# A change to a kernel

A Trainium2 kernel in Tile for eight cores. Each change is traced through the code before it is run; then its result is given, and at the end why.

## The inputs

From the reference program:

~~~python
D_MODEL = 1024
BATCH = 1
SEQ = 512
DEPTH = 1
D_CONV = D_MODEL // 2
CONV_W = 3
D_RWKV = D_MODEL // 2
HEAD_SIZE = 64
N_HEADS = D_RWKV // HEAD_SIZE
DECAY_LORA = 64
ICLR_LORA = 64
GATE_LORA = 128
GN_EPS = 64e-5
D_FF = 2816
RMS_EPS = 1e-6
COLS_A = 3 * D_CONV
COLS_B = 3 * D_RWKV + DECAY_LORA + ICLR_LORA + GATE_LORA
COLS_G = 2 * D_MODEL
COLS_IN = COLS_A + COLS_B + COLS_G
SPLIT_B = [D_RWKV, 2 * D_RWKV, 3 * D_RWKV, 3 * D_RWKV + DECAY_LORA, 3 * D_RWKV + DECAY_LORA + ICLR_LORA]
kernel_name = "hybrid_shortconv_rwkv7_macaron"
_first_inputs = setup_float32
_narrow_inputs = setup_float32
~~~

The reference program's inputs, by name, type and shape, before any split over the cores:

~~~text
x: bfloat16 [1, 512, 1024]
ffn1_norm: bfloat16 [1, 1024]
ffn1_w_gate: bfloat16 [1, 1024, 2816]
ffn1_w_up: bfloat16 [1, 1024, 2816]
ffn1_w_down: bfloat16 [1, 2816, 1024]
mix_norm: bfloat16 [1, 1024]
w_in: bfloat16 [1, 1024, 5376]
conv_w: bfloat16 [1, 3, 512]
w_out_a: bfloat16 [1, 512, 1024]
mu_b: bfloat16 [1, 1792]
w0: bfloat16 [1, 512]
w_decay_up: bfloat16 [1, 64, 512]
a0: bfloat16 [1, 512]
w_iclr_up: bfloat16 [1, 64, 512]
w_gate_up: bfloat16 [1, 128, 512]
k_k: bfloat16 [1, 512]
k_a: bfloat16 [1, 512]
r_k: bfloat16 [1, 8, 64]
ln_x_w: bfloat16 [1, 512]
ln_x_b: bfloat16 [1, 512]
w_out_b: bfloat16 [1, 512, 1024]
w_o: bfloat16 [1, 1024, 1024]
ffn2_norm: bfloat16 [1, 1024]
ffn2_w_gate: bfloat16 [1, 1024, 2816]
ffn2_w_up: bfloat16 [1, 1024, 2816]
ffn2_w_down: bfloat16 [1, 2816, 1024]
final_norm: bfloat16 [1024]
~~~

## The kernel

This version passes the check below. Parts that the changes do not touch are left out, as marked.

~~~python
import numpy as np
import ml_dtypes
import concourse.bass as bass
from concourse import mybir
F32 = mybir.dt.float32
BF = mybir.dt.bfloat16
I32 = mybir.dt.int32
ACT = mybir.ActivationFunctionType
ALU = mybir.AluOpType
C8 = ("core_a", "core_b", "hbm")
GROUPS = [list(range(8))]
T = 512
HW = 256
PW = HW + 4
NH = 2
CC = float(0.5 * np.exp(-0.5) * 64)
ECC = float(np.exp(CC))
ET = mybir.EngineType
EMC = float(np.exp(-CC))
LSC = float(0.5 * np.exp(-0.5))
def input_shard_spec():
    col = (None, None, C8)
    v1 = (None, C8)
    return {
        "ffn1_w_gate": col, "ffn1_w_up": col, "ffn1_w_down": (None, C8, None),
        "ffn2_w_gate": col, "ffn2_w_up": col, "ffn2_w_down": (None, C8, None),
        "mix_norm": v1, "ffn2_norm": v1, "final_norm": (C8,),
        "conv_w": col, "w_out_a": col, "w_out_b": col, "w_o": col,
        "w0": v1, "a0": v1, "k_k": v1, "k_a": v1, "ln_x_w": v1, "ln_x_b": v1,
        "w_decay_up": col, "w_iclr_up": col, "w_gate_up": col,
        "r_k": (None, C8, None),
    }
# ... lines 33 to 35 left out
    same = lambda b: (s // b) == (t // b)
# ... lines 37 to 47 left out
def kernel(tc, ins, outs):
    nc = tc.nc
    out = outs[0]
    V, S, P, G, SP = nc.vector, nc.scalar, nc.tensor, nc.gpsimd, nc.sync
    cdram = nc.inline_tensor(consts(), name="cmats")
    with tc.sbuf_pool(name="w", bufs=1) as wp, \
# ... lines 54 to 58 left out
        def sb(shape, dt, name):
            return wp.tile(shape, dt, name=name)
        xg1 = sb([128, 8, T], BF, "xg1")
        cm = sb([128, 9, 128], BF, "cm")
        prm = sb([128, 32], BF, "prm")
        pf = sb([128, 32], F32, "pf")
# ... lines 65 to 67 left out
        win = sb([128, 8, 7, 128], BF, "win")
# ... lines 69 to 76 left out
        rcv = {(s, h): sb([128, 8, PW if s in "1x" else HW], BF, f"rcv{s}{h}") for s in "1ymx" for h in range(NH)}
# ... lines 78 to 81 left out
        def col(ap):
            return ap.rearrange("(p o) -> p o", o=1)
        def load_x(h):
            SP.dma_start(out=xin[h], in_=ins["x"][0, h * HW:(h + 1) * HW, :].rearrange("(a p) d -> p a d", p=128))
        def load_gu(f, k0, k1):
            for (t_, n) in ((wg, "_w_gate"), (wu, "_w_up")):
                SP.dma_start(out=t_[:, k0:k1, :],
                             in_=ins[f + n][0, k0 * 128:k1 * 128, :].rearrange("(k p) c -> p k c", p=128))
        def load_down(f):
            SP.dma_start(out=wd[:, 0:2, :], in_=ins[f + "_w_down"][0, 0:256, :].rearrange("(k p) c -> p k c", p=128))
            SP.dma_start(out=wd[0:96, 2, :], in_=ins[f + "_w_down"][0, 256:352, :])
# ... lines 93 to 106 left out
        def sm_(n):
            for _ in range(n):
                if smalls:
                    smalls.pop(0)()
        SP.dma_start(out=cm[:, 0, :], in_=cdram[:, 0, :])
        load_x(0)
        SP.dma_start(out=prm[:, 0:8], in_=ins["ffn1_norm"][0].rearrange("(k p) -> p k", p=128))
# ... lines 114 to 119 left out
        SP.dma_start(out=xown[:], in_=ins["x"][0, :, bass.ds(pid * 128, 128)].rearrange("(a p) d -> p a d", p=128))
        SP.dma_start(out=prm[:, 23:24], in_=col(ins["mix_norm"][0]))
        win_s = ins["w_in"][0].rearrange("(k p) c -> p k c", p=128)
        SP.dma_start(out=win[:, :, 3:5, :].rearrange("p k a b -> p k (a b)"), in_=win_s[:, :, 3072:3328])
# ... lines 124 to 130 left out
        SP.dma_start(out=cm[:, 1:9, :], in_=cdram[:, 1:9, :])
        def load_late():
            for j in range(2):
                SP.dma_start(out=win[:, :, 5 + j, :], in_=win_s[:, :, bass.ds(pid * 128 + 3328 + 1024 * j, 128)])
            SP.dma_start(out=wab[0:64], in_=ins["w_out_b"][0].rearrange("(r p) c -> p r c", p=64))
            SP.dma_start(out=wab[64:128], in_=ins["w_out_a"][0].rearrange("(r p) c -> p r c", p=64))
            SP.dma_start(out=wo[:], in_=ins["w_o"][0].rearrange("(k p) c -> p k c", p=128))
        ident = cm[:, 0, :]
# ... lines 139 to 170 left out
        with tc.collective(replica_groups=GROUPS, shared_outs=shared_outs, sems=nsem) as cc:
            sems = list(cc.sems)
            def rs_(s, h):
                sem = sems.pop()
                inc = cc.remote_dma_broadcast_einops(a2a[s, h], part[h][:], remote_sem=sem,
                                                     rearrange="R p S f -> S p R f")
                cc.wait_inc(sem, inc, acquire=[a2a[s, h]], acquire_for_writing=[part[h][:]])
            def rs_sum(s, h):
                ps = px.tile([128, 512], F32, name="xx")
                for r in range(8):
                    P.matmul(ps[:, 0:HW], lhsT=ident, rhs=a2a[s, h][:, r, :], start=(r == 0), stop=(r == 7))
                return ps[:, 0:HW]
            def ag_(s, h):
                sem = sems.pop()
                inc = cc.remote_dma_broadcast_einops(rcv[s, h][:], snd[s, h][:], remote_sem=sem,
                                                     repeat="R p f -> S p R f")
                cc.wait_inc(sem, inc, acquire=[rcv[s, h][:]])
            def ev(i, o, a):
                if i % 2:
                    V.tensor_copy(o, a)
                else:
                    S.copy(o, a)
            def rsqrt(xs, name, fill=()):
                fill = list(fill)
                def gap():
                    if fill:
                        fill.pop(0)()
                n, w = xs.shape
                def t_(shape, dt, nm):
                    return wp.tile(shape, dt, name=f"{name}_{nm}")
                it = t_([n, w], I32, "i")
                V.tensor_scalar(it[:], xs.bitcast(I32), 1, None, ALU.logical_shift_right)
                hx = t_([n, w], F32, "h")
                V.tensor_scalar(hx[:], xs, -0.5, None, ALU.mult)
                gap()
                y = t_([n, w], I32, "s")
                V.tensor_scalar(y[:], it[:], -1, 0x5F3759DF, ALU.mult, ALU.add)
                y = y[:].bitcast(F32)
                for i in range(2):
                    gap()
                    t = [t_([n, 1], F32, f"t{i}{c}") for c in range(w)]
                    y2 = t_([n, w], F32, f"y{i}")
                    for c in range(w):
                        yc = y[:, c:c + 1]
                        V.scalar_tensor_tensor(t[c][:], yc, hx[:, c:c + 1], yc, ALU.mult, ALU.mult)
                    gap()
                    for c in range(w):
                        V.scalar_tensor_tensor(y2[:, c:c + 1], t[c][:], 1.5, y[:, c:c + 1], ALU.add, ALU.mult)
                    y = y2[:]
                while fill:
                    gap()
                return y
            def spread(rs, n, name):
                ps = px.tile([128, 512], F32, name="xx")
                for a in range(2):
                    bc = tp.tile([128, 128], F32, name="bc")
                    S.activation(bc[:, 0:n], onf[:, 0:n], ACT.Copy, scale=rs[:, a:a + 1])
                    P.matmul(ps[0:n, a * 128:(a + 1) * 128], lhsT=bc[:, 0:n], rhs=idf[:], start=True, stop=True)
                if name is None:
                    return ps[0:n, 0:HW]
                o = wp.tile([n, HW], F32, name=name)
                S.copy(o[:], ps[0:n, 0:HW])
                return o
            MW = (128, 128, 96)
            def ffn(f, s, h, xgf, getrs, gate_first=False):
                hb = sb([128, 3, HW], BF, f"hb{h}")
                pss = [None] * 3
                def mm(m, i, kr):
                    w = (wg, wu)[i]
                    for k in kr:
                        P.matmul(pss[m][i][0:MW[m], 0:HW], lhsT=w[:, k, m * 128:m * 128 + MW[m]], rhs=xgf(k),
                                 start=(k == 0), stop=(k == 7))
                t2s = [None] * 3
                def gate_evac(m):
                    mw = MW[m]
                    rs = getrs()
                    gs = tp.tile([128, HW], F32, name="gs")
                    V.tensor_tensor(gs[0:mw], pss[m][0][0:mw, 0:HW], rs[0:mw], ALU.mult)
                    th = tp.tile([128, HW], F32, name="th")
                    S.activation(th[0:mw], gs[0:mw], ACT.Tanh, scale=0.5)
                    gr = tp.tile([128, HW], F32, name="gr")
                    V.tensor_tensor(gr[0:mw], gs[0:mw], rs[0:mw], ALU.mult)
                    t2s[m] = (th, gr)
                def gates_first(ms=range(3)):
                    for m in ms:
                        pss[m] = [pb.tile([128, 512], F32, name="sm"), None]
                    for kr in ((range(0, 4), range(4, 8)) if gate_first == "half" else (range(8),)):
                        for m in ms:
                            mm(m, 0, kr)
                def up(m):
                    mw = MW[m]
                    if not gate_first:
                        pss[m] = [pa.tile([128, 512], F32, name="gu"), None]
                        mm(m, 0, range(8))
                    gate_evac(m)
                    pss[m][1] = pa.tile([128, 512], F32, name="gu")
                    mm(m, 1, range(8))
                    th, gr = t2s[m]
                    V.scalar_tensor_tensor(gr[0:mw], th[0:mw], 1.0, gr[0:mw], ALU.add, ALU.mult)
                    V.tensor_tensor(hb[0:mw, m, :], gr[0:mw], pss[m][1][0:mw, 0:HW], ALU.mult)
                def down(j2):
                    ps = pa.tile([128, 2, HW], F32, name="gu")
                    for i in range(2):
                        j = 2 * j2 + i
                        for m in range(3):
                            P.matmul(ps[:, i, :], lhsT=wd[0:MW[m], m, j * 128:(j + 1) * 128], rhs=hb[0:MW[m], m, :],
                                     start=(m == 0), stop=(m == 2))
                    ev(j2, part[h][:, 2 * j2:2 * j2 + 2, :], ps[:])
                    if j2 == 3:
                        rs_(s, h)
                us = [lambda m=m: up(m) for m in range(3)]
                ds = [lambda j=j: down(j) for j in range(4)]
                return gates_first, us, ds
            def send_x(s, h, xf, gcol):
                t = snd[s, h]
                sq = tp.tile([128, HW], BF, name="sq")
                S.activation(sq[:], xf, ACT.Square)
                V.tensor_scalar(t[:, 0:HW], xf, gcol, None, ALU.mult)
                def second():
                    ps = px.tile([128, 512], F32, name="xx")
                    for a in range(2):
                        P.matmul(ps[:, a:a + 1], lhsT=sq[:, a * 128:(a + 1) * 128], rhs=ones[:, 0:1], start=True, stop=True)
                    V.tensor_copy(t[:, HW:HW + 2], ps[:, 0:2])
                    V.tensor_tensor(t[:, HW + 2:PW], ps[:, 0:2], t[:, HW:HW + 2], ALU.subtract)
                    ag_(s, h)
                return second
            toks = {}
            first = {}
            def recv_tok(s, h, fill=()):
                ss = wp.tile([128, 2], F32, name=f"ssum{s}{h}")
                first[s, h] = V.tensor_reduce(ss[:], rcv[s, h][:, :, HW:PW].rearrange("p r (b a) -> p a r b", b=2),
                                mybir.AxisListType.XY, ALU.add)
                se = wp.tile([128, 2], F32, name=f"sse{s}{h}")
                V.tensor_scalar(se[:], ss[:], 1.0 / 1024, 1e-6, ALU.mult, ALU.add)
                return rsqrt(se[:], f"rt{s}{h}", fill)
            def recv_rs(s, h):
                return spread(recv_tok(s, h), 128, f"rs{s}{h}")
            x0 = sb([128, T], F32, "x0")
            def own_x(h):
                pst = px.tile([128, 512], BF, name="xx")
                for a in range(2):
                    P.transpose(pst[:, a * 128:(a + 1) * 128], xown[:, 2 * h + a, :], ident)
                S.copy(x0[:, h * HW:(h + 1) * HW], pst[:, 0:HW])
            def post(s, h, key, gcol):
                hs = slice(h * HW, (h + 1) * HW)
                V.scalar_tensor_tensor(x0[:, hs], rs_sum(s, h), 0.25, x0[:, hs], ALU.mult, ALU.add)
                return send_x(key, h, x0[:, hs], gcol)
            rsx = {}
            def lazy(key, fn):
                def get():
                    if key not in rsx:
                        rsx[key] = fn()
                    return rsx[key]
                return get
            def xsq(h):
                ssx = wp.tile([128, 2], F32, name=f"ssx{h}")
                for a in range(2):
                    sqx = tp.tile([128, 1024], BF, name="of")
                    S.activation(sqx[:], xin[h][:, a, :], ACT.Square, accum_out=ssx[:, a:a + 1])
                sex = wp.tile([128, 2], F32, name=f"sex{h}")
                return ssx, sex
            def xrs(h, st2):
                ssx, sex = st2
                V.tensor_scalar(sex[:], ssx[:], 1.0 / 1024, 1e-6, ALU.mult, ALU.add)
                return rsqrt(sex[:], f"rt0{h}")
            def xtr(h, k2):
                pst = pb.tile([128, 2, HW], BF, name="sm")
                for i in range(2):
                    for a in range(2):
                        k = 2 * k2 + i
                        P.transpose(pst[:, i, a * 128:(a + 1) * 128], xin[h][:, a, k * 128:(k + 1) * 128], ident)
                for i in range(2):
                    k = 2 * k2 + i
                    o = xg1[:, k, h * HW:(h + 1) * HW]
                    if i == 1 and h == 1:
                        S.activation(o, pst[:, i, :], ACT.Copy, scale=pf[:, k:k + 1])
                    else:
                        V.tensor_scalar(o, pst[:, i, :], pf[:, k:k + 1], None, ALU.mult)
            pbuf = [sb([128, 2 + T], BF, f"pbuf{j}") for j in range(5)]
            cubuf = sb([128, 2 + T], BF, "cubuf")
# ... lines 351 to 355 left out
            st["S"] = zst
            qtzs = [sb([64, 2, 384], BF, f"qtz{h}") for h in range(NH)]
            for t_ in qtzs:
                V.memset(t_[:], 0.0)
            gates = {}
            def win_unit(h, j, pool=None):
                o = 2 + h * HW
                if pool is pb:
                    ps = pb.tile([128, 2, HW], F32, name="sm")
                else:
                    ps = pa.tile([128, 2, HW], F32, name="gu")
                for k in range(8):
                    P.matmul(ps[:, 0, :], lhsT=win[:, k, j, :], rhs=rcv["1", h][:, k, 0:HW], start=(k == 0), stop=(k == 7))
                rs = lazy(("1", h), lambda: spread(toks["1", h], 128, f"rs1{h}"))()
                if j < 5:
                    V.tensor_tensor(pbuf[j][:, o:o + HW], ps[:, 0, :], rs[:], ALU.mult)
                else:
                    gs = tp.tile([128, HW], F32, name="gg")
                    V.tensor_tensor(gs[:], ps[:, 0, :], rs[:], ALU.mult)
                    gt = sb([128, HW], F32, f"gt{j}{h}")
                    S.activation(gt[:], gs[:], ACT.Tanh, scale=0.5)
                    gates[j, h] = gt
            def conv_stage(h):
                o = 2 + h * HW
                u = slice(64, 128)
                G.tensor_tensor(cubuf[u, o:o + HW], pbuf[1][u, o:o + HW], pbuf[2][u, o:o + HW], ALU.mult)
                t = [kp_.tile([128, HW], F32, name=f"cv{w}") for w in range(2)]
                for w in range(3):
                    G.tensor_scalar(t[min(w, 1)][u], cubuf[u, o - 2 + w:o - 2 + w + HW], pf[u, 20 + w:21 + w], None, ALU.mult)
                    if w:
                        G.tensor_tensor(t[0][u], t[0][u], t[1][u], ALU.add)
                G.tensor_tensor(snd["y", h][u, :], t[0][u], pbuf[0][u, o:o + HW], ALU.mult)
            def kt_(shape, dt, name):
                return kp_.tile(shape, dt, name=name)
            def tb(n, name, dt=BF, w=HW):
                return kp_.tile([n, w], dt, name=name)
            def mixp(j, n, h):
                o = 2 + h * HW
                ps = pa.tile([128, 2, HW], F32, name="gu")
                P.matmul(ps[0:n, 0, :], lhsT=dg[0:n, j, 1, 0:n], rhs=pbuf[j][0:n, o:o + HW], start=True, stop=False)
                P.matmul(ps[0:n, 0, :], lhsT=dg[0:n, j, 0, 0:n], rhs=pbuf[j][0:n, o - 1:o - 1 + HW], start=False, stop=True)
                return ps[:, 0, :]
            def mix(j, n, h, name):
                ps = mixp(j, n, h)
                m = kt_([128, HW], BF, f"{name}{h}")
                S.copy(m[0:n], ps[0:n])
                return m
            id64 = cm[0:64, 0, 0:64]
            inv_in, tts_out = {}, {}
            def inverse(hs):
                pairs = [(h, a) for h in hs for a in range(2)]
                NM = {(h, a): inv_in[h][0][a] for h, a in pairs}
                NO = {(h, a): inv_in[h][1][a] for h, a in pairs}
                q1, q2, tt, y1 = {}, {}, {}, {}
                for p in pairs:
                    n = f"{p[0]}{p[1]}"
                    ps = pb.tile([128, 2, 128], F32, name="sm")
                    P.matmul(ps[:, 0], lhsT=NM[p][:, 1, :], rhs=NM[p][:, 0, :], start=True, stop=True)
                    P.matmul(ps[:, 1], lhsT=NM[p][:, 0, :], rhs=NM[p][:, 1, :], start=True, stop=True)
                    q1[p] = kt_([128, 2, 2, 128], BF, f"q1{n}")
                    V.tensor_tensor(q1[p][:, :, 1, :], NM[p][:], cm[:, 0:1, :].broadcast_to([128, 2, 128]), ALU.add)
                    S.copy(q1[p][:, :, 0, :], ps[:])
                yield
                for p in pairs:
                    n = f"{p[0]}{p[1]}"
                    ps = pb.tile([128, 2, 2, 128], F32, name="sm")
                    P.matmul(ps[:, 0], lhsT=q1[p][:, 1, 0, :], rhs=q1[p][:, 0], start=True, stop=True)
                    P.matmul(ps[:, 1], lhsT=q1[p][:, 0, 0, :], rhs=q1[p][:, 1], start=True, stop=True)
                    q2[p] = kt_([128, 2, 2, 128], BF, f"q2{n}")
                    S.copy(q2[p][:, :, 0, :], ps[:, :, 0, :])
                    V.tensor_tensor(q2[p][:, :, 1, :], ps[:, :, 1, :], q1[p][:, :, 1, :], ALU.add)
                yield
                for p in pairs:
                    n = f"{p[0]}{p[1]}"
                    ps = pb.tile([128, 2, 128], F32, name="sm")
                    P.matmul(ps[:, 0], lhsT=q2[p][:, 1, 0, :], rhs=q2[p][:, 0, 1, :], start=True, stop=True)
                    P.matmul(ps[:, 1], lhsT=ident, rhs=q2[p][:, 1, 1, :], start=True, stop=False)
                    P.matmul(ps[:, 1], lhsT=q2[p][:, 0, 0, :], rhs=q2[p][:, 1, 1, :], start=False, stop=True)
                    tt[p] = kt_([128, 2, 128], BF, f"tn{n}1")
                    V.tensor_tensor(tt[p][:, 0, :], ps[:, 0], q2[p][:, 0, 1, :], ALU.add)
                    S.copy(tt[p][:, 1, :], ps[:, 1])
                for j in range(3):
                    yield
                    for i, p in enumerate(pairs):
                        ps = pb.tile([128, 512], F32, name="sm")
                        P.matmul(ps[:, 0:128], lhsT=NO[p][:, j, :], rhs=tt[p][:, 0, :], start=True, stop=True)
                        y1[p] = kt_([128, 128], BF, f"y1{p[0]}{p[1]}")
                        if i % 2 == 0:
                            S.copy(y1[p][:], ps[:, 0:128])
                        else:
                            V.tensor_copy(y1[p][:], ps[:, 0:128])
                    yield
                    for i, p in enumerate(pairs):
                        t, y = tt[p], y1[p]
                        ps = pb.tile([128, 2, 128], F32, name="sm")
                        if j < 2:
                            P.matmul(ps[:, 0], lhsT=t[:, 1, :], rhs=y[:], start=True, stop=True)
                        P.matmul(ps[:, 1], lhsT=ident, rhs=t[:, 1, :], start=True, stop=False)
                        P.matmul(ps[:, 1], lhsT=y[:], rhs=t[:, 1, :], start=False, stop=True)
                        t2 = kt_([128, 2, 128], BF, f"tn{p[0]}{p[1]}{j % 2}")
                        if j < 2:
                            V.tensor_tensor(t2[:, 0, :], ps[:, 0], t[:, 0, :], ALU.add)
                        if j == 2 and i % 2 == 1:
                            V.tensor_copy(t2[:, 1, :], ps[:, 1])
                        else:
                            S.copy(t2[:, 1, :], ps[:, 1])
                        tt[p] = t2
                for h in hs:
                    tts_out[h] = [tt[h, a] for a in range(2)]
                yield
            def wkv(h):
                L = slice(0, 64)
                kps = mixp(1, 64, h)
                ksq = tb(64, "ksq")
                S.activation(ksq[:], kps[L], ACT.Square, scale=pf[L, 15:16])
                k_ = kt_([64, HW], BF, f"mk{h}")
                S.copy(k_[:], kps[L])
                yield
                lps = mixp(3, 128, h)
                th = tb(64, "thw")
                S.activation(th[:], lps[0:64], ACT.Tanh)
                lo = tb(128, "mlo")
                V.tensor_copy(lo[64:128], lps[64:128])
                nps = px.tile([128, 512], F32, name="xx")
                for a in range(2):
                    P.matmul(nps[:, a:a + 1], lhsT=ksq[:, a * 128:(a + 1) * 128], rhs=ones[0:64, 0:1], start=True, stop=True)
                kse = wp.tile([128, 2], F32, name=f"kse{h}")
                V.tensor_scalar(kse[:], nps[:, 0:2], 1e-24, None, ALU.max)
                kkr = tb(64, "kkr")
                rt = rsqrt(kse[:], f"rnt{h}",
                           [lambda: V.tensor_scalar(kkr[:], k_[L], pf[L, 15:16], None, ALU.mult)])
                yield
                zps = pb.tile([128, 512], F32, name="sm")
                P.matmul(zps[0:64, 0:HW], lhsT=wlo[0:64, :], rhs=th[:], start=True, stop=True)
                aps = pb.tile([128, 512], F32, name="sm")
# ... lines 491 to 514 left out
                AR = kt_([64, 2, 2, 128], BF, f"AR{h}")
# ... lines 516 to 534 left out
                for a in range(2):
                    sc = pb.tile([128, 4, 128], F32, name="sm")
                    nn = pb.tile([128, 512], F32, name="sm")
# ... lines 538 to 540 left out
                    NM = kt_([128, 2, 128], BF, f"NM{a}{h}")
                    V.tensor_tensor(NM[:, 0, :], nn[:, 0:128], cm[:, 8, :], ALU.mult)
                    V.tensor_tensor(NM[:, 1, :], sc[:, 0, :], cm[:, 4, :], ALU.mult)
                    ES = kt_([128, 4, 128], BF, f"ES{a}{h}")
# ... lines 545 to 550 left out
                for a in range(2):
                    NO = kt_([128, 3, 128], BF, f"NO{a}{h}")
# ... lines 553 to 560 left out
                tps = pa.tile([128, 2, 4, 64], BF, name="gu")
# ... lines 562 to 571 left out
                def bonus():
# ... lines 573 to 579 left out
                    bg = pa.tile([128, 2, HW], F32, name="gu")
# ... lines 581 to 583 left out
                    V.tensor_tensor(bv[:], bg[0:64, 0, :], v_[L], ALU.mult)
                    A1 = kt_([64, HW], F32, f"A1{h}")
                    V.tensor_scalar(A1[:], bg[0:64, 1, :], pf[L, 17:18], None, ALU.mult)
                    B1 = kt_([64, HW], F32, f"B1{h}")
                    V.scalar_tensor_tensor(B1[:], bv[:], pf[L, 18:19], bg[0:64, 1, :], ALU.add, ALU.mult)
                    h_["A1"], h_["B1"] = A1, B1
                bonus()
                yield
                aps = pa.tile([128, 2, HW], F32, name="gu")
                for a in range(2):
                    P.matmul(aps[:, a, 0:64], lhsT=A3s[a][:, 1, :], rhs=tok[:, a, 4, :], start=True, stop=True)
                S.copy(tok[:, :, 1, :], aps[:, :, 0:64])
                yield
                tts = tts_out[h]
                wxp = [pb.tile([128, 512], F32, name="sm") for _ in range(2)]
                wx = kt_([128, 2, 2, 64], BF, f"wx{h}")
                for a in range(2):
                    P.matmul(wxp[a][:, 0:128], lhsT=tts[a][:, 1, :], rhs=tok[:, a, 0:2, :], start=True, stop=True)
                    o = wx[:, a].rearrange("p a b -> p (a b)")
                    if a == 0:
                        V.tensor_copy(o, wxp[a][:, 0:128])
                    else:
                        S.copy(o, wxp[a][:, 0:128])
                yield
                gps = [pb.tile([128, 2, 256], F32, name="sm") for _ in range(2)]
                gi = kt_([64, 2, 2, 64], BF, f"gi{h}")
                hd = kt_([64, 2, 2, 64], F32, f"hd{h}")
                dc2 = dcs[:].rearrange("p (a c) -> p a c", c=2)
                for c in range(2):
                    rows = slice(c * 64, c * 64 + 64)
                    for a in range(2):
                        P.matmul(gps[c][0:64, a, 0:64], lhsT=wx[rows, a, 0, :], rhs=tok[rows, a, 2, :], start=True, stop=True)
                        P.matmul(gps[c][0:64, a, 64:128], lhsT=tok[rows, a, 2, :], rhs=wx[rows, a, 1, :], start=True, stop=False)
                        P.matmul(gps[c][0:64, a, 64:128], lhsT=tok[rows, a, 3, :], rhs=tok[rows, a, 4, :], start=False, stop=True)
                    V.tensor_tensor(gi[:, :, c, :], gps[c][0:64, :, 0:64], id64.unsqueeze(1).broadcast_to([64, 2, 64]), ALU.add)
                for c in range(2):
                    V.tensor_tensor(hd[:, :, c, :], gps[c][0:64, :, 64:128], dc2[:, :, c].unsqueeze(2).broadcast_to([64, 2, 64]), ALU.mult)
                qps = pb.tile([128, 512], F32, name="sm")
                for a in range(2):
                    P.matmul(qps[0:64, cs[a]], lhsT=wx[:, a, 0, :], rhs=A3s[a][:, 0, :], start=True, stop=True)
                qt = qtzs[h]
                V.tensor_tensor(qt[:].rearrange("p a (c t) -> p a c t", t=192)[:, :, :, 0:64],
                                pc2(qps[0:64, 0:HW]), pc(AR[:, :, 1, :]), ALU.add)
                yield
                Sc = []
                for ci in range(4):
                    a, c = divmod(ci, 2)
                    rows = slice(c * 64, c * 64 + 64)
                    S0 = st["S"]
                    Sc.append(S0)
                    sps = pb.tile([128, 512], F32, name="sm")
                    P.matmul(sps[0:64, 0:64], lhsT=gi[:, a, c, :], rhs=S0[:], start=True, stop=True)
                    S1 = sb([64, 64], BF, f"S{h}{ci}")
                    V.scalar_tensor_tensor(S1[:], sps[0:64, 0:64], dcs[:, ci:ci + 1], hd[:, a, c, :], ALU.mult, ALU.add)
                    st["S"] = S1
                    yield
                yield
                for a in range(2):
                    yps = pb.tile([128, 512], F32, name="sm")
                    P.matmul(yps[:, 0:64], lhsT=A3s[a][:, 0, :], rhs=wx[:, a, 1, :], start=True, stop=False)
                    P.matmul(yps[:, 0:64], lhsT=A3s[a][:, 2, :], rhs=tok[:, a, 4, :], start=False, stop=False)
                    for c in range(2):
                        P.matmul(yps[:, 0:64], lhsT=qt[:, a, c * 128:c * 128 + 128], rhs=Sc[2 * a + c][:],
                                 start=False, stop=(c == 1))
                    bs = wp.tile([128, 6], F32, name=f"bs{h}{a}")
                    V.bn_stats(bs[:], yps[:, 0:64])
                    ba = wp.tile([128, 2], F32, name=f"ba{h}{a}")
                    V.bn_aggr(ba[:], bs[:])
                    V.tensor_scalar(gve[:, 2 * h + a:2 * h + a + 1], ba[:, 1:2], 64e-5, None, ALU.add)
                    ygn[h, a] = (yps, ba)
                    yield
                AB[h] = (h_["A1"], h_["B1"])
            gve = sb([128, 4], F32, "gve")
            ygn, AB = {}, {}
            def gnorm():
                rstd = rsqrt(gve[:], "rstd")
                for h in range(NH):
                    ytok = kt_([128, 2, 64], BF, f"ytok{h}")
                    for a in range(2):
                        V.tensor_scalar(ytok[:, a, :], ygn[h, a][0][:, 0:64], ygn[h, a][1][:, 0:1], rstd[:, 2 * h + a:2 * h + a + 1],
                                        ALU.subtract, ALU.mult)
                    pst = pa.tile([128, 512], BF, name="gu")
                    for a in range(2):
                        P.transpose(pst[0:64, a * 128:(a + 1) * 128], ytok[:, a, :], ident)
                    yy = tb(64, "yy", F32)
                    V.tensor_tensor(yy[:], pst[0:64, 0:HW], AB[h][0][:], ALU.mult)
                    V.tensor_tensor(snd["y", h][0:64, :], yy[:], AB[h][1][:], ALU.add)
                    ag_("y", h)
            def out1(h):
                ya = pb.tile([128, 512], F32, name="sm")
                yb = pb.tile([128, 512], F32, name="sm")
                for r in range(8):
                    P.matmul(yb[:, 0:HW], lhsT=wab[0:64, r, :], rhs=rcv["y", h][0:64, r, :], start=(r == 0), stop=(r == 7))
                    P.matmul(ya[:, 0:HW], lhsT=wab[64:128, r, :], rhs=rcv["y", h][64:128, r, :], start=(r == 0), stop=(r == 7))
                m1 = tp.tile([128, HW], F32, name="m1")
                V.scalar_tensor_tensor(m1[:], gates[5, h][:], 1.0, ya[:, 0:HW], ALU.add, ALU.mult)
                m2 = tp.tile([128, HW], F32, name="m2")
                V.scalar_tensor_tensor(m2[:], gates[6, h][:], 1.0, yb[:, 0:HW], ALU.add, ALU.mult)
                V.tensor_tensor(snd["m", h][:], m1[:], m2[:], ALU.add)
                ag_("m", h)
            def out2(h):
                ps = pa.tile([128, 2, HW], F32, name="gu")
                for k in range(8):
                    P.matmul(ps[:, 0, :], lhsT=wo[:, k, :], rhs=rcv["m", h][:, k, :], start=(k == 0), stop=(k == 7))
                hs = slice(h * HW, (h + 1) * HW)
                V.scalar_tensor_tensor(x0[:, hs], ps[:, 0, :], 0.5, x0[:, hs], ALU.mult, ALU.add)
                return send_x("x", h, x0[:, hs], pf[:, 24:25])
            def final(h):
                rsf = recv_tok("f", h)
                for a in range(2):
                    cs = slice(a * 128, (a + 1) * 128)
                    pst = pb.tile([128, 1024], BF, name="sm")
                    for k in range(8):
                        P.transpose(pst[:, k * 128:(k + 1) * 128], rcv["f", h][:, k, cs], ident)
                    of = tp.tile([128, 1024], BF, name="of")
                    S.activation(of[:, 0:512], pst[:, 0:512], ACT.Copy, scale=rsf[:, a:a + 1])
                    V.tensor_scalar(of[:, 512:1024], pst[:, 512:1024], rsf[:, a:a + 1], None, ALU.mult)
                    t0 = h * HW + a * 128
                    SP.dma_start(out=out[0, t0:t0 + 128, :], in_=of[:])
            bonus_units = {}
            def conv_unit(h):
                conv_stage(h)
            def step(g, *more):
                try:
                    l = next(g)
                except StopIteration:
                    return False
                for f in (l or ()):
                    f()
                return True
            def schedule():
                sA = xsq(0)
                for k2 in range(4):
                    xtr(0, k2)
                rtA = xrs(0, sA)
                gfA, uA, dA = ffn("ffn1", 1, 0, lambda k: xg1[:, k, 0:HW],
                                  lazy(("0", 0), lambda: spread(rtA, 128, "rs00")), gate_first="half")
                gfA()
                uA[0]()
# ... lines 723 to 728 left out
                own_x(0)
                lzB = lazy(("0", 1), lambda: spread(rtB, 128, "rs01"))
                gfB, uB, dB = ffn("ffn1", 1, 1, lambda k: xg1[:, k, HW:T], lzB, gate_first=True)
                dA[0]()
# ... lines 733 to 754 left out
                A = wkv(0)
# ... lines 756 to 763 left out
                load_late()
                load_gu("ffn2", 0, 8)
                load_down("ffn2")
                step(A)
                step(A)
                toks["1", 1] = recv_tok("1", 1)
                with tc.issue_after(first["1", 1].ins):
                    step(A)
                win_unit(1, 1)
                step(A)
                win_unit(1, 3)
                B = wkv(1)
                step(B)
                win_unit(1, 0)
                step(B)
                step(A)
                win_unit(1, 2)
                step(B)
                step(A)
                win_unit(1, 4)
                step(B)
                conv_stage(0)
                step(B)
                step(A)
                step(B)
                step(B)
                I = inverse([0, 1])
                step(I)
                step(B)
                win_unit(0, 5)
                step(I)
                win_unit(0, 6)
                step(I)
                win_unit(1, 5)
                step(I)
                step(I)
                step(B)
                step(I)
                win_unit(1, 6)
                step(I)
                step(B)
                conv_stage(1)
                while step(I):
                    pass
                step(A)
                step(B)
                step(A)
                step(B)
                for _ in range(4):
                    step(A)
                step(A)
                step(B)
                step(A)
                step(B)
                while step(A):
                    pass
                while step(B):
                    pass
                gnorm()
                gfA2, uA2, dA2 = ffn("ffn2", 2, 0, lambda k: rcv["x", 0][:, k, 0:HW],
                                     lazy(("x", 0), lambda: spread(toks["x", 0], 128, "rsx0")), gate_first=True)
                gfB2, uB2, dB2 = ffn("ffn2", 2, 1, lambda k: rcv["x", 1][:, k, 0:HW],
                                     lazy(("x", 1), lambda: spread(toks["x", 1], 128, "rsx1")), gate_first=True)
                out1(0)
                out1(1)
                x0s = out2(0)
                x0s()
                x1s = out2(1)
                x1s()
                toks["x", 0] = recv_tok("x", 0)
                gfA2()
                uA2[0]()
                toks["x", 1] = recv_tok("x", 1)
                uA2[1]()
                uA2[2]()
                gfB2()
                for d in dA2:
                    d()
                uB2[0]()
                uB2[1]()
                pf0 = post(2, 0, "f", pf[:, 25:26])
                uB2[2]()
                pf0()
                for d in dB2:
                    d()
                final(0)
                post(2, 1, "f", pf[:, 25:26])()
                final(1)
            with tc.manual_schedule(engines={ET.PE, ET.Pool}):
                schedule()
~~~

## The check

Each version is built for the chip and then run in the instruction-level simulator with its race detector on. The run must end, and the outputs must be finite and agree with the reference within bounds. A version can fail by a data race, a semaphore race, a deadlock, NaN or inf, wrong values, a read of memory that it has not written, or a refusal by the build. The simulator fills memory that was never written with NaN and refuses most reads of bytes that still belong to an earlier tile. Tile gives a tile its slot at its first write; tiles of one tag take their slots in the order in which the code first writes them, while other ready work may be reordered; a deadlock over slots is found when the kernel is built.

## Change 1, to the kernel above

~~~diff
--- before.py
+++ after.py
@@ -262,7 +262,8 @@
                     if not gate_first:
                         pss[m] = [pa.tile([128, 512], F32, name="gu"), None]
                         mm(m, 0, range(8))
-                    gate_evac(m)
+                    if t2s[m] is None:
+                        gate_evac(m)
                     pss[m][1] = pa.tile([128, 512], F32, name="gu")
                     mm(m, 1, range(8))
                     th, gr = t2s[m]
@@ -280,6 +281,7 @@
                         rs_(s, h)
                 us = [lambda m=m: up(m) for m in range(3)]
                 ds = [lambda j=j: down(j) for j in range(4)]
+                gates_first.evac = gate_evac
                 return gates_first, us, ds
             def send_x(s, h, xf, gcol):
                 t = snd[s, h]
@@ -325,7 +327,7 @@
             def xsq(h):
                 ssx = wp.tile([128, 2], F32, name=f"ssx{h}")
                 for a in range(2):
-                    sqx = tp.tile([128, 1024], BF, name="of")
+                    sqx = kp_.tile([128, 1024], BF, name="sqx")
                     S.activation(sqx[:], xin[h][:, a, :], ACT.Square, accum_out=ssx[:, a:a + 1])
                 sex = wp.tile([128, 2], F32, name=f"sex{h}")
                 return ssx, sex
@@ -402,6 +404,9 @@
                 return m
             id64 = cm[0:64, 0, 0:64]
             inv_in, tts_out = {}, {}
+            def both(p, f, g):
+                for u in ((f, g) if p[1] == 0 else (g, f)):
+                    u()
             def inverse(hs):
                 pairs = [(h, a) for h in hs for a in range(2)]
                 NM = {(h, a): inv_in[h][0][a] for h, a in pairs}
@@ -422,8 +427,8 @@
                     P.matmul(ps[:, 0], lhsT=q1[p][:, 1, 0, :], rhs=q1[p][:, 0], start=True, stop=True)
                     P.matmul(ps[:, 1], lhsT=q1[p][:, 0, 0, :], rhs=q1[p][:, 1], start=True, stop=True)
                     q2[p] = kt_([128, 2, 2, 128], BF, f"q2{n}")
-                    S.copy(q2[p][:, :, 0, :], ps[:, :, 0, :])
-                    V.tensor_tensor(q2[p][:, :, 1, :], ps[:, :, 1, :], q1[p][:, :, 1, :], ALU.add)
+                    both(p, lambda: S.copy(q2[p][:, :, 0, :], ps[:, :, 0, :]),
+                         lambda: V.tensor_tensor(q2[p][:, :, 1, :], ps[:, :, 1, :], q1[p][:, :, 1, :], ALU.add))
                 yield
                 for p in pairs:
                     n = f"{p[0]}{p[1]}"
@@ -432,8 +437,8 @@
                     P.matmul(ps[:, 1], lhsT=ident, rhs=q2[p][:, 1, 1, :], start=True, stop=False)
                     P.matmul(ps[:, 1], lhsT=q2[p][:, 0, 0, :], rhs=q2[p][:, 1, 1, :], start=False, stop=True)
                     tt[p] = kt_([128, 2, 128], BF, f"tn{n}1")
-                    V.tensor_tensor(tt[p][:, 0, :], ps[:, 0], q2[p][:, 0, 1, :], ALU.add)
-                    S.copy(tt[p][:, 1, :], ps[:, 1])
+                    both(p, lambda: S.copy(tt[p][:, 1, :], ps[:, 1]),
+                         lambda: V.tensor_tensor(tt[p][:, 0, :], ps[:, 0], q2[p][:, 0, 1, :], ALU.add))
                 for j in range(3):
                     yield
                     for i, p in enumerate(pairs):
@@ -454,8 +459,9 @@
                         P.matmul(ps[:, 1], lhsT=y[:], rhs=t[:, 1, :], start=False, stop=True)
                         t2 = kt_([128, 2, 128], BF, f"tn{p[0]}{p[1]}{j % 2}")
                         if j < 2:
-                            V.tensor_tensor(t2[:, 0, :], ps[:, 0], t[:, 0, :], ALU.add)
-                        if j == 2 and i % 2 == 1:
+                            both(p, lambda: S.copy(t2[:, 1, :], ps[:, 1]),
+                                 lambda: V.tensor_tensor(t2[:, 0, :], ps[:, 0], t[:, 0, :], ALU.add))
+                        elif i % 2 == 1:
                             V.tensor_copy(t2[:, 1, :], ps[:, 1])
                         else:
                             S.copy(t2[:, 1, :], ps[:, 1])
@@ -605,19 +611,21 @@
                     else:
                         S.copy(o, wxp[a][:, 0:128])
                 yield
-                gps = [pb.tile([128, 2, 256], F32, name="sm") for _ in range(2)]
+                gps = pb.tile([128, 2, 2, 64], F32, name="sm")
+                hps = pb.tile([128, 2, 2, 64], F32, name="sm")
                 gi = kt_([64, 2, 2, 64], BF, f"gi{h}")
-                hd = kt_([64, 2, 2, 64], F32, f"hd{h}")
-                dc2 = dcs[:].rearrange("p (a c) -> p a c", c=2)
                 for c in range(2):
                     rows = slice(c * 64, c * 64 + 64)
                     for a in range(2):
-                        P.matmul(gps[c][0:64, a, 0:64], lhsT=wx[rows, a, 0, :], rhs=tok[rows, a, 2, :], start=True, stop=True)
-                        P.matmul(gps[c][0:64, a, 64:128], lhsT=tok[rows, a, 2, :], rhs=wx[rows, a, 1, :], start=True, stop=False)
-                        P.matmul(gps[c][0:64, a, 64:128], lhsT=tok[rows, a, 3, :], rhs=tok[rows, a, 4, :], start=False, stop=True)
-                    V.tensor_tensor(gi[:, :, c, :], gps[c][0:64, :, 0:64], id64.unsqueeze(1).broadcast_to([64, 2, 64]), ALU.add)
+                        P.matmul(gps[0:64, c, a, :], lhsT=wx[rows, a, 0, :], rhs=tok[rows, a, 2, :], start=True, stop=True)
+                V.tensor_tensor(gi[:].rearrange("p a c t -> p c a t"), gps[0:64],
+                                id64.unsqueeze(1).unsqueeze(1).broadcast_to([64, 2, 2, 64]), ALU.add)
                 for c in range(2):
-                    V.tensor_tensor(hd[:, :, c, :], gps[c][0:64, :, 64:128], dc2[:, :, c].unsqueeze(2).broadcast_to([64, 2, 64]), ALU.mult)
+                    rows = slice(c * 64, c * 64 + 64)
+                    for a in range(2):
+                        P.matmul(hps[0:64, c, a, :], lhsT=tok[rows, a, 2, :], rhs=wx[rows, a, 1, :], start=True, stop=False)
+                        P.matmul(hps[0:64, c, a, :], lhsT=tok[rows, a, 3, :], rhs=tok[rows, a, 4, :], start=False, stop=False)
+                yield
                 qps = pb.tile([128, 512], F32, name="sm")
                 for a in range(2):
                     P.matmul(qps[0:64, cs[a]], lhsT=wx[:, a, 0, :], rhs=A3s[a][:, 0, :], start=True, stop=True)
@@ -631,10 +639,9 @@
                     rows = slice(c * 64, c * 64 + 64)
                     S0 = st["S"]
                     Sc.append(S0)
-                    sps = pb.tile([128, 512], F32, name="sm")
-                    P.matmul(sps[0:64, 0:64], lhsT=gi[:, a, c, :], rhs=S0[:], start=True, stop=True)
+                    P.matmul(hps[0:64, c, a, :], lhsT=gi[:, a, c, :], rhs=S0[:], start=False, stop=True)
                     S1 = sb([64, 64], BF, f"S{h}{ci}")
-                    V.scalar_tensor_tensor(S1[:], sps[0:64, 0:64], dcs[:, ci:ci + 1], hd[:, a, c, :], ALU.mult, ALU.add)
+                    V.tensor_scalar(S1[:], hps[0:64, c, a, :], dcs[:, ci:ci + 1], None, ALU.mult)
                     st["S"] = S1
                     yield
                 yield
@@ -655,13 +662,13 @@
                 AB[h] = (h_["A1"], h_["B1"])
             gve = sb([128, 4], F32, "gve")
             ygn, AB = {}, {}
-            def gnorm():
-                rstd = rsqrt(gve[:], "rstd")
-                for h in range(NH):
-                    ytok = kt_([128, 2, 64], BF, f"ytok{h}")
-                    for a in range(2):
-                        V.tensor_scalar(ytok[:, a, :], ygn[h, a][0][:, 0:64], ygn[h, a][1][:, 0:1], rstd[:, 2 * h + a:2 * h + a + 1],
-                                        ALU.subtract, ALU.mult)
+            def gnorm(h):
+                rstd = rsqrt(gve[:, 2 * h:2 * h + 2], f"rstd{h}")
+                ytok = kt_([128, 2, 64], BF, f"ytok{h}")
+                for a in range(2):
+                    V.tensor_scalar(ytok[:, a, :], ygn[h, a][0][:, 0:64], ygn[h, a][1][:, 0:1], rstd[:, a:a + 1],
+                                    ALU.subtract, ALU.mult)
+                def fin():
                     pst = pa.tile([128, 512], BF, name="gu")
                     for a in range(2):
                         P.transpose(pst[0:64, a * 128:(a + 1) * 128], ytok[:, a, :], ident)
@@ -669,6 +676,23 @@
                     V.tensor_tensor(yy[:], pst[0:64, 0:HW], AB[h][0][:], ALU.mult)
                     V.tensor_tensor(snd["y", h][0:64, :], yy[:], AB[h][1][:], ALU.add)
                     ag_("y", h)
+                return fin
+            def warm(n):
+                ps = px.tile([128, 512], F32, name="xx")
+                for _ in range(n):
+                    P.matmul(ps[:], lhsT=ident, rhs=cm[:, 1:5, :], start=True, stop=True)
+            def gate_gen(h, j):
+                ps = px.tile([128, 512], F32, name="xx")
+                for k in range(8):
+                    P.matmul(ps[:, 0:HW], lhsT=win[:, k, j, :], rhs=rcv["1", h][:, k, 0:HW], start=(k == 0), stop=(k == 7))
+                    if k % 2:
+                        yield
+                gs = tp.tile([128, HW], F32, name="gg")
+                V.tensor_tensor(gs[:], ps[:, 0:HW], rsx["1", h][:], ALU.mult)
+                gt = sb([128, HW], F32, f"gt{j}{h}")
+                S.activation(gt[:], gs[:], ACT.Tanh, scale=0.5)
+                gates[j, h] = gt
+                yield
             def out1(h):
                 ya = pb.tile([128, 512], F32, name="sm")
                 yb = pb.tile([128, 512], F32, name="sm")
@@ -688,18 +712,26 @@
                 hs = slice(h * HW, (h + 1) * HW)
                 V.scalar_tensor_tensor(x0[:, hs], ps[:, 0, :], 0.5, x0[:, hs], ALU.mult, ALU.add)
                 return send_x("x", h, x0[:, hs], pf[:, 24:25])
-            def final(h):
-                rsf = recv_tok("f", h)
+            def final_tr(h):
+                ps = []
                 for a in range(2):
                     cs = slice(a * 128, (a + 1) * 128)
-                    pst = pb.tile([128, 1024], BF, name="sm")
-                    for k in range(8):
-                        P.transpose(pst[:, k * 128:(k + 1) * 128], rcv["f", h][:, k, cs], ident)
-                    of = tp.tile([128, 1024], BF, name="of")
-                    S.activation(of[:, 0:512], pst[:, 0:512], ACT.Copy, scale=rsf[:, a:a + 1])
-                    V.tensor_scalar(of[:, 512:1024], pst[:, 512:1024], rsf[:, a:a + 1], None, ALU.mult)
+                    for i in range(2):
+                        pst = (pb, px)[i].tile([128, 512], BF, name=("sm", "xx")[i])
+                        for k in range(4):
+                            P.transpose(pst[:, k * 128:(k + 1) * 128], rcv["f", h][:, 4 * i + k, cs], ident)
+                        ps.append(pst)
+                return ps
+            def final_out(h, ps):
+                for a in range(2):
                     t0 = h * HW + a * 128
-                    SP.dma_start(out=out[0, t0:t0 + 128, :], in_=of[:])
+                    for i in range(2):
+                        of = tp.tile([128, 512], BF, name=f"of{i}")
+                        if i == 0:
+                            S.activation(of[:], ps[2 * a + i][:], ACT.Copy, scale=toks["f", h][:, a:a + 1])
+                        else:
+                            V.tensor_scalar(of[:], ps[2 * a + i][:], toks["f", h][:, a:a + 1], None, ALU.mult)
+                        SP.dma_start(out=out[0, t0:t0 + 128, i * 512:i * 512 + 512], in_=of[:])
             bonus_units = {}
             def conv_unit(h):
                 conv_stage(h)
@@ -790,64 +822,89 @@
                 I = inverse([0, 1])
                 step(I)
                 step(B)
-                win_unit(0, 5)
-                step(I)
-                win_unit(0, 6)
-                step(I)
-                win_unit(1, 5)
                 step(I)
                 step(I)
+                conv_stage(1)
                 step(B)
                 step(I)
-                win_unit(1, 6)
                 step(I)
                 step(B)
-                conv_stage(1)
+                step(A)
                 while step(I):
                     pass
                 step(A)
                 step(B)
                 step(A)
-                step(B)
-                for _ in range(4):
+                g5, g6 = gate_gen(0, 5), gate_gen(0, 6)
+                for g in (g5, g5, g6, g6):
                     step(A)
-                step(A)
-                step(B)
+                    step(g)
                 step(A)
                 step(B)
                 while step(A):
                     pass
+                fA = gnorm(0)
+                for g in (g5, g5, g6, g6):
+                    step(B)
+                    step(g)
+                step(g5)
+                step(g6)
                 while step(B):
                     pass
-                gnorm()
-                gfA2, uA2, dA2 = ffn("ffn2", 2, 0, lambda k: rcv["x", 0][:, k, 0:HW],
-                                     lazy(("x", 0), lambda: spread(toks["x", 0], 128, "rsx0")), gate_first=True)
-                gfB2, uB2, dB2 = ffn("ffn2", 2, 1, lambda k: rcv["x", 1][:, k, 0:HW],
-                                     lazy(("x", 1), lambda: spread(toks["x", 1], 128, "rsx1")), gate_first=True)
+                fA()
+                fB = gnorm(1)
+                g5, g6 = gate_gen(1, 5), gate_gen(1, 6)
+                for _ in range(4):
+                    step(g5)
+                for _ in range(4):
+                    step(g6)
+                fB()
+                step(g5)
+                step(g6)
+                lz = [lazy(("x", h), lambda h=h: spread(toks["x", h], 128, f"rsx{h}")) for h in range(NH)]
+                gfA2, uA2, dA2 = ffn("ffn2", 2, 0, lambda k: rcv["x", 0][:, k, 0:HW], lz[0], gate_first=True)
+                gfB2, uB2, dB2 = ffn("ffn2", 2, 1, lambda k: rcv["x", 1][:, k, 0:HW], lz[1], gate_first=True)
+                warm(6)
                 out1(0)
                 out1(1)
+                warm(6)
                 x0s = out2(0)
                 x0s()
                 x1s = out2(1)
                 x1s()
                 toks["x", 0] = recv_tok("x", 0)
-                gfA2()
+                gfA2((0, 1))
+                lz[0]()
+                gfA2.evac(0)
+                gfA2((2,))
+                gfA2.evac(1)
                 uA2[0]()
-                toks["x", 1] = recv_tok("x", 1)
+                with tc.issue_after(first["x", 0].ins):
+                    toks["x", 1] = recv_tok("x", 1)
                 uA2[1]()
                 uA2[2]()
-                gfB2()
+                gfB2((0, 1))
+                lz[1]()
+                gfB2((2,))
                 for d in dA2:
                     d()
                 uB2[0]()
                 uB2[1]()
+                uB2[2]()
+                dB2[0]()
+                dB2[1]()
                 pf0 = post(2, 0, "f", pf[:, 25:26])
-                uB2[2]()
+                dB2[2]()
+                dB2[3]()
                 pf0()
-                for d in dB2:
-                    d()
-                final(0)
-                post(2, 1, "f", pf[:, 25:26])()
-                final(1)
+                warm(4)
+                pf1 = post(2, 1, "f", pf[:, 25:26])
+                pf1()
+                p0 = final_tr(0)
+                toks["f", 0] = recv_tok("f", 0)
+                final_out(0, p0)
+                toks["f", 1] = recv_tok("f", 1)
+                p1 = final_tr(1)
+                final_out(1, p1)
             with tc.manual_schedule(engines={ET.PE, ET.Pool}):
                 schedule()
~~~

### Trace

1. The diff, in order.
 - `up`: `gate_evac` runs only if `t2s[m] is None`; `gates_first.evac` exposes it.
 - `xsq`: the square scratch moves from tp tag `of` to kp_ tag `sqx`, 2 KiB per partition.
 - `inverse`: the helper `both` orders the S and V evacuations by parity of `p[1]`; `q2` and `tn…` tiles are touched.
 - `wkv`: two `gps` banks become one `gps` and one `hps`, each [128,2,2,64] F32 in tag `sm`. `hd` and `sps` go. The scan accumulates into `hps`. One yield is added.
 - `gnorm` is split per half, with `rstd{h}` and a `fin`.
 - `warm` and `gate_gen` are new, in px tag `xx`.
 - `final` is split into `final_tr` and `final_out`, with tags `of0` and `of1`.
 - The schedule is reordered.

2. `up` and `evac`. For half 0 of ffn2, `gfA2((0, 1))` fills `pss[0]` and `pss[1]`, then `lz[0]()`, `evac(0)`, `gfA2((2,))`, `evac(1)`. `uA2[0]` and `uA2[1]` find `t2s` set and skip; `uA2[2]` finds None and evacuates. Is a `gs`, `th` or `gr` slot overrun? `evac(0)` and `evac(1)` leave two live (th, gr) pairs before `uA2[0]` consumes the first. The bufs of tp are left out. Even with two, the third pair comes in `uA2[2]`, after both consumers are written. With one, `evac(1)` would stall on a consumer in `uA2[0]`; the printed lines do not settle this.

3. `both`. The lambdas run inside the call, so late binding of `p`, `ps`, `t2` or `t` cannot occur. In the last trip j=2 the `elif i % 2 == 1` matches the old branch `j == 2 and i % 2 == 1`, and the `else` copies as before. The same bytes are written and only the order changes. Closed.

4. `gps` in the new form. Each tile is 2*2*64*4 = 1024 bytes, inside one 2 KiB bank. The four products are single `start=True, stop=True` matmuls on distinct columns, so a later start leaves the data of an earlier one. The evacuation views `gi` as p c a t and `gps[0:64]` in the same order, with [64,2,2,64] on all three operands and one PSUM input. Values and legality hold.

5. Does `gps` mix row tiles in a bank? For c=0, `rows` is 0:64; for c=1 it is 64:128; both write partitions 0:64 of one bank. The removed code had `gps[c]`, one bank per row tile. The Trainium skill (PSUM) says different row tiles may not write one bank × quadrant at the same time, and that such a pair raises a collision or gives wrong sums. Queue order between the (c=0, a=1) and (c=1, a=0) matmuls does not by itself separate them. The same holds in `hps`. This is a real hazard on the chip; whether the simulator's detector models overlap between two TensorE instructions is not shown.

6. `hps` accumulation, by hand. The issue order is:
 - (0,0): `start=True`, then `start=False, stop=False`;
 - (0,1): the same;
 - (1,0): the same;
 - (1,1): the same.

 All write partitions 0:64, which are quadrants 0 and 1 of one bank. The Trainium skill (PSUM) states that a first matmul clears the written-bits of the whole 2 KiB bank on the quadrants it writes, not just its own columns. After (0,0) its 64 columns have bits set and hold the full h. The start of (0,1) clears those bits while the data stays. The start of (1,0) clears (0,1), and the start of (1,1) clears (1,0). At the end only the columns of (1,1) have bits set.

7. Is each group complete before the next start, as in `NM`/`ps[:, 1]` elsewhere? No: the scan returns with `P.matmul(hps[0:64, c, a, :], lhsT=gi[:, a, c, :], rhs=S0[:], start=False, stop=True)`.
 - ci=0 is a=0, c=0: bits clear, so gi·S0 overwrites h. In half 0, `st["S"]` begins as `zst`, apparently the zero state (its fill is left out), so S1 would be 0 in place of h·dc.
 - ci=1 is a=0, c=1: overwritten, again without h.
 - ci=2 is a=1, c=0: overwritten.
 - ci=3 is a=1, c=1: bits set, so it accumulates correctly.

 The old form was S1 = sps·dc + h·dc, so the new form (sps + h)·dc is equal only with the sum intact. Three of four chunk updates per half lose h. Could another instruction set the bits again? Between the last `hps` start and the scan, `qps` is its own tile, and two live tiles do not share a bank. Nothing restores them. All values remain finite.

8. Does the loss reach the output? `Sc[2 * a + c]` feeds `yps`, then bn_stats, `gnorm`, `snd["y", h]`, `out1`, and the residual. With zero states entering every chunk of half 0, contributions across its chunk borders vanish before normalisation. The size of the effect in the output against the bound cannot be computed here, but group normalisation keeps the error at the order of the signal.

9. Slots in `sm`. The old code held four `yps` until `gnorm`, so pb has at least four. In the new order `hps` of half 0 ends with scan 3, before its `yps`; `fA = gnorm(0)` reads the two `yps` before `hps` of half 1 is consumed. No release waits on a later PE instruction.

10. Slots in `xx`. `g5` and `g6` each hold a bank across yields: two steps each, two more, then one to evacuate. That needs two px banks, and no other `xx` user is written between them in the printed lines. The px count is left out. Five steps per generator do occur, so `gates[5, h]` and `gates[6, h]` exist before `out1`. `rsx["1", 1]` is made by `win_unit(1, 1)`; that for half 0 would come from lines left out.

11. `gnorm(h)`. `gve[:, 2*h:2*h+2]` is written by the two `yps` steps of that half before the call, and `AB[h]` is set when the generator ends. `rstd{h}` gives distinct tile names. Clean.

12. `warm`: `cm[:, 1:5, :]` is 512 columns, one full bank, and is loaded; nobody reads the result. `final_tr`: 512 BF columns are 1 KiB, and indices 4*i+k cover 0..7. `final_out` pairs `ps[2 * a + i]` with columns i*512, and `toks["f", h]` is assigned before each use. Those hold.

13. Weighing. By the page's rule for a chip, step 7 follows on every schedule from program order on TensorE and the written-bits. Step 5 is a possible bank conflict that would come earlier if the detector sees it. The slot questions stay open without support for a fault. The forecast is wrong finite values, from the chunk contributions that the scan overwrites in `hps`.

Verdict before the run: it gives wrong values (chance of passing: 14 in 100).

### Result

The version failed with a data race.

~~~text
concourse.bass_interp.WorkerRaceCondition: Worker process crashed during simulation: 1 (exit code 1), 2 (exit code 1), 3 (exit code 1), 4 (exit code 1), 5 (exit code 1), 6 (exit code 1), 7 (exit code 1), 8 (exit code 1)
Worker 1 raised bass_rust.PsumBankConflict: PSUM bank conflict (core 0): PE WRITE(sm_1374) and the earlier PE WRITE(sm_1374) both use PSUM bank 4, partitions 0-31, and nothing orders them: the earlier instruction is PE instruction #856 and engine PE is only synchronized with PE instructions through #848. PSUM collision: two Tensor Engine matmuls from different row tiles (stationary operands at SBUF partitions 0 and 64, tiling mode 64x64) write the same PSUM bank quadrant (partitions 0-63 and 0-63) without ordering. The PE array runs different row tiles of one tiling mode concurrently; on trn2  [cut]
Prior Instruction I-1378 :  PE Matmult out=[dt.float32@sm_1374_set+64:[[256, 64], [1, 64]]] in=[dt.bfloat16@tok0_1001_set+448:[[640, 64], [1, 64]], dt.bfloat16@wx0_1362_set+128:[[256, 64], [1, 64]]] start_tensor_calc=True stop_tensor_calc=True tile_size=(64, 64) tile_position=(0, 0) ldweights=False  layer=timed_kernel
Current Instruction I-1379 :  PE Matmult out=[dt.float32@sm_1374_set+128:[[256, 64], [1, 64]]] in=[dt.bfloat16@tok0_1001_set+41088:[[640, 64], [1, 64]], dt.bfloat16@wx0_1362_set+16384:[[256, 64], [1, 64]]] start_tensor_calc=True stop_tensor_calc=True tile_size=(64, 64) tile_position=(64, 0) ldweights=False  layer=timed_kernel
Prior Instruction Traceback:
File "kernel.py", line 910, in kernel
schedule()
File "kernel.py", line 837, in schedule
step(A)
File "kernel.py", line 740, in step
l = next(g)
File "kernel.py", line 620, in wkv
P.matmul(gps[0:64, c, a, :], lhsT=wx[rows, a, 
~~~

## Trying a fix

Step 5 found it: I-1378 is gps (c=0, a=1, offset 64, position (0, 0)), I-1379 is (c=1, a=0, offset 128, position (64, 0)); #856 exceeds #848. A repair needs one bank per c, for hps too, and a cure for steps 6 and 7.

~~~diff
--- before.py
+++ after.py
@@ -612,18 +612,16 @@
                         S.copy(o, wxp[a][:, 0:128])
                 yield
-                gps = pb.tile([128, 2, 2, 64], F32, name="sm")
-                hps = pb.tile([128, 2, 2, 64], F32, name="sm")
+                gps = [pb.tile([128, 2, 2, 64], F32, name="sm") for _ in range(2)]
                 gi = kt_([64, 2, 2, 64], BF, f"gi{h}")
                 for c in range(2):
                     rows = slice(c * 64, c * 64 + 64)
                     for a in range(2):
-                        P.matmul(gps[0:64, c, a, :], lhsT=wx[rows, a, 0, :], rhs=tok[rows, a, 2, :], start=True, stop=True)
-                V.tensor_tensor(gi[:].rearrange("p a c t -> p c a t"), gps[0:64],
-                                id64.unsqueeze(1).unsqueeze(1).broadcast_to([64, 2, 2, 64]), ALU.add)
+                        P.matmul(gps[c][0:64, 0, a, :], lhsT=wx[rows, a, 0, :], rhs=tok[rows, a, 2, :], start=True, stop=True)
+                    V.tensor_tensor(gi[:, :, c, :], gps[c][0:64, 0], id64.unsqueeze(1).broadcast_to([64, 2, 64]), ALU.add)
                 for c in range(2):
                     rows = slice(c * 64, c * 64 + 64)
                     for a in range(2):
-                        P.matmul(hps[0:64, c, a, :], lhsT=tok[rows, a, 2, :], rhs=wx[rows, a, 1, :], start=True, stop=False)
-                        P.matmul(hps[0:64, c, a, :], lhsT=tok[rows, a, 3, :], rhs=tok[rows, a, 4, :], start=False, stop=False)
+                        P.matmul(gps[c][0:64, 1, a, :], lhsT=tok[rows, a, 2, :], rhs=wx[rows, a, 1, :], start=(a == 0), stop=False)
+                        P.matmul(gps[c][0:64, 1, a, :], lhsT=tok[rows, a, 3, :], rhs=tok[rows, a, 4, :], start=False, stop=False)
                 yield
                 qps = pb.tile([128, 512], F32, name="sm")
@@ -640,7 +638,7 @@
                     S0 = st["S"]
                     Sc.append(S0)
-                    P.matmul(hps[0:64, c, a, :], lhsT=gi[:, a, c, :], rhs=S0[:], start=False, stop=True)
+                    P.matmul(gps[c][0:64, 1, a, :], lhsT=gi[:, a, c, :], rhs=S0[:], start=False, stop=True)
                     S1 = sb([64, 64], BF, f"S{h}{ci}")
-                    V.tensor_scalar(S1[:], hps[0:64, c, a, :], dcs[:, ci:ci + 1], None, ALU.mult)
+                    V.tensor_scalar(S1[:], gps[c][0:64, 1, a, :], dcs[:, ci:ci + 1], None, ALU.mult)
                     st["S"] = S1
                     yield
~~~

Each bank now has one row tile until the scan; its first product into bank 1 waits, through S1, for ci=0 and everything before it on TensorE. With start only at a=0, later products find clear bits, overwrite, and the scan adds. Both sm tiles now live through the scan, at most four with half 0's yps, which likely fits. A refusal of the start=False opening or a hidden slot or px fault remains possible. Chance of passing: 74 in 100.

The patched version stopped with an error in the simulator.

~~~text
concourse.bass_interp.WorkerFailure: Worker process crashed during simulation: 1 (exit code 1), 2 (exit code 1), 3 (exit code 1), 4 (exit code 1), 5 (exit code 1), 6 (exit code 1), 7 (exit code 1), 8 (exit code 1)
Worker 1 raised RuntimeError: I-1409: start=False matmul into sm_1374 outside an open accumulation group in that PSUM bank (none started, already stopped, or the data belongs to another group): missing start=True?
(The other workers' errors are in this exception's `raised`, and on stderr.)
~~~

### A second try, on top of the first

The bank conflict is gone, but the first patch fell short in its flags. sm_1374 is the first gps tile, c=0. I-1409 is likely the scan's product for ci=2 (a=1, c=0). The start at a=0 opened one group for the bank, and both sums of h went into it. The product of ci=0 (a=0, c=0) then carried `stop=True` and closed it; ci=2 returned to the bank with `start=False`, which the message calls already stopped. Bank c=1 has the same slip at ci=1 and ci=3. Restarting at ci=2 would clear the bits and lose h. Each chunk needs a complete group: two products of h, then the scan's, before the next start in that bank. So a=1's pair follows the read for a=0, one chunk before ci=3 at the latest, leaving S1 to order the row tiles.

~~~diff
--- before.py
+++ after.py
@@ -619,9 +619,10 @@
                         P.matmul(gps[c][0:64, 0, a, :], lhsT=wx[rows, a, 0, :], rhs=tok[rows, a, 2, :], start=True, stop=True)
                     V.tensor_tensor(gi[:, :, c, :], gps[c][0:64, 0], id64.unsqueeze(1).broadcast_to([64, 2, 64]), ALU.add)
+                def hprod(c, a):
+                    rows = slice(c * 64, c * 64 + 64)
+                    P.matmul(gps[c][0:64, 1, a, :], lhsT=tok[rows, a, 2, :], rhs=wx[rows, a, 1, :], start=True, stop=False)
+                    P.matmul(gps[c][0:64, 1, a, :], lhsT=tok[rows, a, 3, :], rhs=tok[rows, a, 4, :], start=False, stop=False)
                 for c in range(2):
-                    rows = slice(c * 64, c * 64 + 64)
-                    for a in range(2):
-                        P.matmul(gps[c][0:64, 1, a, :], lhsT=tok[rows, a, 2, :], rhs=wx[rows, a, 1, :], start=(a == 0), stop=False)
-                        P.matmul(gps[c][0:64, 1, a, :], lhsT=tok[rows, a, 3, :], rhs=tok[rows, a, 4, :], start=False, stop=False)
+                    hprod(c, 0)
                 yield
                 qps = pb.tile([128, 512], F32, name="sm")
@@ -641,4 +642,6 @@
                     S1 = sb([64, 64], BF, f"S{h}{ci}")
                     V.tensor_scalar(S1[:], gps[c][0:64, 1, a, :], dcs[:, ci:ci + 1], None, ALU.mult)
+                    if a == 0:
+                        hprod(c, 1)
                     st["S"] = S1
                     yield
~~~

Every group in both banks now starts, sums and stops before the next one starts there. In bank 1, the pair for a=1 waits for the read by V in ci=1, hence for that chunk's product; ci=3 waits through the state of ci=2, issued after the pair. No tile is added. The order rests on Tile serializing PE and V within a bank; later slot, px or value faults are still untested. Chance of passing: 80 in 100.

The patched version passed the check.

The run confirms that separate banks, S1's order and complete groups pass together; the first patch was run without the second and met no bank conflict before it stopped, the second was never run without the first, and the patched version was not run on a chip. It cures the conflict and keeps h. It gives up the single `gps` bank and the one-instruction `gi` evacuation. Two of the four h pairs now sit inside the scan, and both `sm` tiles last through it. The bufs are left out; that four `sm` tiles fit rests on step 9's count, since the old code held four `yps` until `gnorm`. No other printed place needs mending.

## Why change 1 failed

The Trainium skill's PSUM page leaves the order of matmuls from different row tiles in one bank and quadrant to software; issue order does not suffice. Before the change `gps[c]` gave each row tile its own bank. A chip would be harmed: the page reports a collision error at four or more fp32 columns per matmul, and these write 64.

A second rule belongs to h. A start clears the written-bits of the whole bank on its quadrants, so a sum that is resumed after another start there is overwritten. The old `hd` and `sps` needed no resuming. In the first try the check also refused the scan's `start=False` matmul, once a stop had closed the group in that bank. That refusal belongs to the check: by the same page a stop changes nothing on a chip, where the first try's single h start already left h's bits set for the scan. So the first patch removed the fault that a chip would meet, and the second patch only satisfies the check.

The trace in hindsight. Step 5 found the cause, named the very pair (c=0, a=1) and (c=1, a=0), and noted the removed `gps[c]`. It then left it at "whether the simulator's detector models overlap between two TensorE instructions is not shown", and step 13 ranked it only "possible". But the skill leaves the synchronization between row tiles to software, and no wait stands between the two matmuls. So the forecast of wrong finite values, in step 13 and the verdict, names the wrong kind of failure. `gps` also comes before `hps` and the scan, so it is met first.

Steps 6 and 7 rest on the whole-bank clearing rule and stand as reasoning about a chip: there three of the four sums lose h. No run showed those values. The first run stopped earlier, and the first try had already removed the later start before its own run stopped. The patched version ends each chunk's sum before the next start in its bank.

Step 9's "at least four" `yps` live until `gnorm` fits the old schedule. The pass shows that the slots of `sm` and `xx` suffice for the patched version, which settles for it what step 10 left open.

To carry over. When an edit changes which matmuls write a PSUM bank, list the stationary operand's start partition and the tiling mode for each matmul: if two row tiles of one tiling mode write the same bank and quadrant with no wait or explicit drain between them, treat it as a certain conflict, ahead of any wrong-value fault later on. Then follow the starts of each bank and quadrant, not of each column range, and let none fall there while a sum is still to be resumed. For the check, also resume no sum after a stop has closed the group in its bank.
